# A change to a kernel

A Trainium2 kernel in raw Bass. Each change is traced through the code before it is run; then its result is given, and at the end why.

## The inputs

From the reference program:

~~~python
D_MODEL = 1024
BATCH = 1
SEQ = 256
DEPTH = 2
DN_ALPHA = (2.0 * DEPTH) ** 0.25
DN_BETA = (8.0 * DEPTH) ** -0.25
LN_EPS = 1e-5
NEG_INF = -1e30
D_FF = 256 * ((8 * D_MODEL // 3 + 255) // 256)
MACARON_WEIGHT = 0.5
CONV_CH = D_MODEL
CONV_WIDTH = 31
SSM_D_INNER = D_MODEL
SSM_HEAD_DIM = 64
SSM_HEADS = SSM_D_INNER // SSM_HEAD_DIM
SSM_GROUPS = 4
SSM_HEADS_PER_GROUP = SSM_HEADS // SSM_GROUPS
SSM_STATE = 128
SSM_CONV_WIDTH = 4
SSM_CHUNK = 256
SSM_CONV_DIM = SSM_D_INNER + 2 * SSM_GROUPS * SSM_STATE
NSA_HEAD_DIM = 64
NSA_HEADS = D_MODEL // NSA_HEAD_DIM
NSA_KV_HEADS = 4
NSA_GQA = NSA_HEADS // NSA_KV_HEADS
CMP_LEN = 32
CMP_STRIDE = 16
CMP_HIDDEN = 2 * NSA_HEAD_DIM
SEL_BLOCK = 64
N_SELECT = 16
WINDOW = 512
Q_BLOCK = 64
FORCED_SCORE = 1e4
ROPE_THETA = 10000.0
N_BRANCH = 3
A_IN = 2 * CONV_CH
B_IN = 2 * SSM_D_INNER + 2 * SSM_GROUPS * SSM_STATE + SSM_HEADS
C_IN = NSA_HEADS * NSA_HEAD_DIM + 6 * NSA_KV_HEADS * NSA_HEAD_DIM + 3 * NSA_HEADS
def setup_inputs(seed=0):
    out = dict(first_inputs(seed))
    for name, value in second_inputs(seed + 1).items():
        if name != "x":
            out[name + "_2"] = value
    return out
def setup_inputs(seed=0):
    import zlib
    import numpy as np
    out = dict(_drawn_inputs(seed))
    spreads = {}
    factors = {'ada_b': 8.0,
     'conv_a_b': 8.0,
     'norm_a_g': 8.0,
     'norm_a_b': 8.0,
     'ssm_conv_b': 8.0,
     'ssm_a_log': 2.668,
     'ssm_d': 6.433,
     'ssm_norm_w': 8.0,
     'cmp_pe_k': 8.0,
     'cmp_pe_v': 8.0,
     'cmp_k_w1': 8.0,
     'cmp_k_w2': 8.0,
     'cmp_v_w1': 4.925,
     'cmp_v_w2': 4.173,
     'norm_mix_2': 3.054,
     'att_q_norm_2': 8.0,
     'att_k_norm_2': 8.0,
     'att_sinks_2': 61.792,
     'm_head_norm_2': 7.019}
    for name, (base, spread) in spreads.items():
        noise = np.random.default_rng([zlib.crc32(name.encode()), seed]).standard_normal(out[name].shape)
        drawn = base * np.exp(spread * noise) if base else spread * noise
        out[name] = __import__('jax').numpy.asarray(drawn.astype(out[name].dtype))
    for name, factor in factors.items():
        out[name] = (out[name] * factor).astype(out[name].dtype)
    return out
~~~

## The kernel

This version passes the check below. Parts that the changes do not touch are left out, as marked.

~~~python
from contextlib import ExitStack
import numpy as np
import concourse.bass as bass
from concourse import mybir
F32 = mybir.dt.float32
F32R = mybir.dt.float32r
BF16 = mybir.dt.bfloat16
ALU = mybir.AluOpType
ACT = mybir.ActivationFunctionType
AX = mybir.AxisListType.X
P = 128
S = 256
D = 1024
ND = D // P
DEPTH = 2
RING = 9
HIGH = 3
FF = 2816
NF = FF // P
FF2 = 4096
NF2 = FF2 // P
TAPS_A, TAPS_B = 31, 4
NXB = 16
# ... lines 24 to 44 left out
C_ATT = C_SSM + 12
C_PC = C_ATT + 16
C_WO = C_PC + 8
C_FFN1 = C_WO + 8
N1 = C_FFN1 + 3 * NF
# ... lines 50 to 61 left out
N2 = E_FFN + 2 * NF2
def mix1(i):
    if i < C_CK:
        return i - C_MIX
    if i < C_PA:
# ... lines 67 to 72 stand in the diff
def gate_b(n):
    return C_SSM + 3 * (n // 2) + 2 * (n % 2)
def gate_c(n):
    return C_ATT + (n if n < 3 else 2 * n - 2)
# ... lines 77 to 83 stand in the diff
    for name, n in parts:
        out[name] = at
        at += n
    out["all"] = at
    return out
PAR1 = offsets([("ada_b", 72), ("ada_next", 16), ("ln_g", 24), ("ln_b", 24), ("aw", ND * TAPS_A), ("ab", 8), ("ag", 8), ("abb", 8),
                ("xw", NXB * TAPS_B), ("xb", NXB), ("nw", 8), ("dsk", 8), ("dtb", 1), ("alog", 1),
# ... lines 91 to 119 left out
    for par in range(2):
# ... lines 121 to 154 left out
class Modulation:
    def __init__(self, sem):
        self.landed = [sem(f"ada_landed{k}") for k in range(ND)]
# ... lines 158 to 163 left out
class Stream:
    def __init__(self, per_layer, landed, done, base=0):
        self.n, self.landed, self.done, self.base = per_layer, landed, done, base
    def first(self, l):
        return self.base + l * self.n
    def slot(self, l, i):
        return (self.first(l) + i) % RING
    def landed_value(self, l, i, rounds=0):
        return 16 * ((self.first(l) + i) // RING + 1 + rounds)
# ... lines 173 to 179 stand in the diff
    dtt=1, dttc=1, acs=1, acsc=1, xt=4, xdt=4, cb=4, cbm=4, bc=16, ee=16, arg=16, mm=16, yh=16, ysil=8, bnorm=8,
    cs=2, csr=2, cmx=2, cex=2, cp=2, ct=2, ptc=2, sc=16, nmx=16, ex=16, pr=16, tr=16, ptt=16, oc=4, vtt=2)
SIGNALS2 = dict(
    usq=16, uvar=2, usd=2, copied=11, hsq=4, hvar=9, hsd=9, qn=5, rotp=5, rope=5, dup=1,
    dupc=1, fexp=1, mt=1, rt=1, mtc=1, qk=4, qkm=4, bc=4, me=4, arg=4, ee=4, mm=4, num=4, absd=4, hh=4, hm=4,
    sc=4, nmx=4, ex=4, pr=4, tr=4, ptt=4, pv=4, oc=2, gcopy=8, outsg=1, outm=8, relu=NF2, hid=NF2, hidhi=NF2, hidlo=NF2, xres=8,
    umod=16, uhi=16, ulo=16, hi=2 * NF2 + MIX2, lo=NF2, lo_g=NF2 + MIX2, vtt=1, vtc=1)
SHARED = ("umod", "uhi", "ulo", "copied", "arg", "ee", "mm", "sc", "ex", "pr", "vtt")
# ... lines 188 to 191 left out
def memory(nc, ctx):
    def sb(name, n, dt=F32):
        return ctx.enter_context(nc.sbuf_tensor(name, [P, n], dt))
    def typed_twice(name, n):
        with nc.sbuf_tensor(name, [P, n], F32) as whole:
            pass
        return whole, sb(name + "_parts", n, F32R)
    m = Buffers()
    def tiles(a, n):
        return a.rearrange("p (n t) -> p n t", n=n)
    m.ring, m.low = typed_twice("ring", RING * 1024)
    m.high = sb("high", HIGH * 1024, F32R)
    h, hparts = typed_twice("h", ND * S)
    m.h, m.uhi = tiles(h[:], ND), tiles(hparts[:], ND)
    u, ulo = typed_twice("u", ND * S)
    m.u, m.ulo = tiles(u[:], ND), tiles(ulo[:], ND)
    eb = sb("eb", 2048)
    cmp_, cmp_parts = typed_twice("cmp", 2048)
    m.par2 = sb("par2", DEPTH * PAR2["all"])
    m.rs_h = sb("rs_h", S)
    m.entry = sb("entry", 96)
    m.ln_last = sb("ln_last", 16)
# ... lines 214 to 223 stand in the diff
    vt = sb("vt", 1024)
    gr = sb("gr", 512)
    vb = sb("vb", 1024)
    small = sb("small", 512)
    sg = sb("sg", 1024)
    st = sb("st", 512)
    m.con = sb("con", CON["all"])
    m.con_of = lambda name, n=P, at=0: m.con[:, CON[name] + at:CON[name] + at + n]
    m.conb = sb("conb", max(CON1["all"], CON2["all"]))
    m.par = sb("par", PAR1["all"])
    m.cvec = sb("cvec", 16)
    m.mod = sb("mod", 72)
    m.sc1 = sb("sc1", 24)
    m.raw = sb("raw", 24)
    m.raw_moved = sb("raw_moved", 16)
    m.zero = sb("zero", 512, BF16)
    m.eb, m.pt = eb, pt
    m.ada = [buf[:, k * 1024:(k + 1) * 1024] for buf, n in ((xc, 4), (z, 2), (qr, 2)) for k in range(n)]
# ... lines 242 to 245 left out
    m.uhi_ffn = tiles(acr[:], ND)
    m.sq = tiles(eb[:], ND)
    m.silu = tiles(pt[:, 0:768], 3)
    m.hid, m.hidlo = tiles(pt[:, 768:1536], 3), tiles(ptr[:, 768:1536], 3)
# ... lines 250 to 255 stand in the diff
    m.xdt = xp[:, 0:2048].rearrange("p (a f) -> p a f", a=2)
    m.yb = tiles(xp[:, 2048:4096], ND)
    m.xc = tiles(xc[:], NXB)
    m.pcmp = cmp_[:, 0:1024].rearrange("p (a h n) -> p a h n", a=2, h=16)
    m.ptc = cmp_[:, 1024:2048].rearrange("p (g t) -> p g t", g=4)
    m.z = tiles(z[:], ND)
    m.qr = tiles(qr[:], ND)
# ... lines 263 to 286 left out
    m.gate_a = tiles(pt[:, 2048:4096], ND)
    m.sq_a = m.gate_a
    m.gate_b_raw = [(kraw, sg)[n // 4][:, (n % 4) * S:(n % 4 + 1) * S] for n in range(8)]
    m.gate_b_halves = [tiles(kraw[:], 4), tiles(sg[:], 4)]
    m.gate_b = tiles(xc[:, 2048:4096], ND)
    m.gate_c = m.z
    m.gate2 = tiles(xp[:, 0:4096], 16)
# ... lines 294 to 299 left out
    m.mm = pt[:, 768:1536].rearrange("p (b t) -> p b t", b=2)
# ... lines 301 to 324 left out
    m.ps = ctx.enter_context(nc.psum_tensor("ps", [P, 8, 512], F32))
    return m
def chunk_of(m, i):
    at = ((m.first + i) % RING) * 1024
    return m.ring[:, at:at + 1024]
def chunk_tile(m, i, k, a=0, b=P):
    return chunk_of(m, i)[:, k * P + a:k * P + b]
def high_of(m, i):
    at = ((m.first + i) % HIGH) * 1024
    return m.high[:, at:at + 1024]
def low_of(m, i):
    at = ((m.first + i) % RING) * 1024
    return m.low[:, at:at + 1024]
def product3(mm, out, m, i, k, xh, xl, start, stop, cols=(0, P), **kw):
    a, b = k * P + cols[0], k * P + cols[1]
    hi, lo = high_of(m, i)[:, a:b], low_of(m, i)[:, a:b]
    mm(out, hi, xh, start=start, stop=False, **kw)
    mm(out, hi, xl, start=False, stop=False, **kw)
    return mm(out, lo, xh, start=False, stop=stop, **kw)
def two(ps, bank, a=0, n=256):
    return ps[:, bank, a:a + 2 * n].rearrange("p (n t) -> p n t", n=2)
def stream_weights(sp, m, source, stream):
    def load(c, it=0):
        src = source[bass.ds(c + it * RING, 1)].rearrange("a p n -> (a p) n")
        slot = stream.slot(0, c)
        sp.wait_ge(stream.done, stream.done_value(0, c - RING, it))
        sp.dma_start(m.ring[:, slot * 1024:(slot + 1) * 1024], src).then_inc(stream.landed[slot], 16)
# ... lines 352 to 360 left out
        last = mm(m.ps[:, 7, j:j + 1], m.ada_acc[:, j * P:(j + 1) * P], m.con_of("ones", 1), start=True, stop=True)
    last.then_inc(ada.columns, 1)
def modulation_rows(t, mm, m, ada, g):
    for k in range(ND):
        t.wait_ge(ada.landed[k], 16 * (g + 1))
# ... lines 366 to 371 left out
        last = nc.tensor.transpose(m.ps[:, 3, a * P:(a + 1) * P], m.ada_rows[:, a * P:(a + 1) * P], m.con_of("ident"))
    return last
def tensor1(nc, t, m, sem, stream, ada):
    ps, con = m.ps, m.con_of
    landed, done = stream.landed, stream.done
    mm = nc.tensor.matmul
    def layer(l):
        m.first = stream.first(l)
        at = lambda name, k: l * SIGNALS1[name] + k
        landed_at = lambda i, rounds=0: stream.landed_value(l, i, rounds)
        done_at = lambda i, rounds=0: stream.done_value(l, i, rounds)
        c1 = lambda name, n=P, at=0: m.conb[:, CON1[name] + at:CON1[name] + at + n]
        def low_made(i):
            if i < C_PA:
                t.wait_ge(sem["lo_g"], at("lo_g", NF + mix1(i) + 1))
            else:
                t.wait_ge(sem["lo_m"], at("lo_m", mix1(i) - FRONT + 1))
        def project(i, out):
            low_made(i)
            for k in range(ND):
                last = product3(mm, out, m, i, k, m.uhi[:, k], m.ulo[:, k], start=k == 0, stop=k == ND - 1)
# ... lines 393 to 403 left out
        def ffn(q, cb):
# ... lines 405 to 408 left out
            def up(i, f, fk):
                for c in range(2):
                    t.wait_ge(sem["lo"], at("lo", 2 * NF * q + 2 * fk + c + 1))
                    for k in range(ND):
                        last = product3(mm, ps[:, 4 + f % 3, c * S:(c + 1) * S], m, i + c, k, m.uhi_ffn[:, k], m.ulo[:, k],
                                        start=k == 0, stop=k == ND - 1)
                    last.then_inc(done, 1)
# ... lines 416 to 422 stand in the diff
                        if k == ND - 1:
                            last.then_inc(done, 1)
            def down(i, f, fk, last=False):
                t.wait_ge(sem["lo_g"], at("lo_g", q * (NF + FRONT) + fk + 1))
                t.wait_ge(sem["hidlo"], at("hidlo", q * NF + fk + 1))
                for n in range(ND):
                    x = product3(mm, ps[:, n // 2, (n % 2) * S:(n % 2 + 1) * S], m, i, n, m.hidhi[:, f % 3],
# ... lines 430 to 440 left out
            for f in range(19, NF):
# ... lines 442 to 447 left out
        unit = lambda j: 4 + j % 4
        j = 0
        for n in range(8):
            if n >= 4:
                t.wait_ge(sem["glu"], at("glu", n - 3))
            elif n == 3:
                t.wait_ge(sem["sg"], at("sg", 1))
            if n == 0:
                low_made(C_GLU + 1)
                for k in range(ND):
                    t.wait_ge(sem["ulo"], at("ulo", 8 + k + 1))
                    for c in range(2):
                        last = product3(mm, ps[:, unit(3 * c), c * S:(c + 1) * S], m, C_GLU + c, k, m.uhi[:, k], m.ulo[:, k],
# ... lines 461 to 510 left out
        def project_gate_a(n):
            if n == 0:
                t.wait_ge(sem["xconv"], at("xconv", NXB))
# ... lines 514 to 521 left out
        def out_product(i, out, src):
            t.wait_ge(landed[stream.slot(l, i)], landed_at(i))
            for k in range(ND):
                last = mm(out, chunk_tile(m, i, k), src[:, k], start=k == 0, stop=k == 7)
            last.then_inc(done, 1)
# ... lines 527 to 548 left out
        for b in range(2):
            t.wait_ge(sem["kpe"], at("kpe", b + 1))
            for c in range(2):
                i = C_CK + 2 * b + c
                t.wait_ge(landed[stream.slot(l, i)], landed_at(i))
# ... lines 554 to 614 left out
            t.wait_ge(sem["mm"], at("mm", h + 1))
# ... lines 616 to 620 left out
        for a in range(2):
            t.wait_ge(sem["xdt"], at("xdt", 2 * a + 2))
            for h in range(16):
                lo = 64 * (h % 2)
# ... lines 625 to 629 left out
        t.wait_ge(sem["outm"], at("outm", 3))
# ... lines 631 to 646 left out
        for h in range(16):
# ... lines 648 to 652 left out
            if h < 15:
                if r == 0:
                    if g == 0:
                        t.wait_ge(sem["csr"], at("csr", 2))
                    else:
                        t.wait_ge(sem["outm"], at("outm", 4 + g))
# ... lines 659 to 699 left out
        def scores(i):
# ... lines 701 to 704 left out
            for r in range(4):
                h = 4 * g + r
                lo = 64 * (h % 2)
                last = mm(score_view(ps, i, a)[:, place_of(r)], m.qr[lo:lo + 64, h // 2, a * P:(a + 1) * P],
                          m.kr[lo:lo + 64, b, g, 0:kl], start=True, stop=True)
# ... lines 710 to 720 left out
        def values(i2):
            g, a = i2 // 2, i2 % 2
            o = ps[:, 0, :].rearrange("p (i t) -> p i t", i=2)
            if a == 0:
                if g >= 1:
                    t.wait_ge(sem["oc"], at("oc", g))
# ... lines 727 to 737 left out
        def three_groups(n):
            i = C_PC + n
            t.wait_ge(landed[stream.slot(l, i)], landed_at(i))
            for k in range(6):
                mm(ps[:, 4 + n, 0:S], chunk_tile(m, i, k), m.oT[:, k], start=k == 0, stop=False)
        def last_group(n):
            i = C_PC + n
# ... lines 745 to 750 stand in the diff
        t.wait_ge(sem["outm"], at("outm", 8))
        t.wait_ge(sem["gcopy"], at("gcopy", 16))
        scores(0)
        scores(1)
# ... lines 755 to 759 left out
        for i in range(16):
# ... lines 761 to 767 left out
            elif i % 2 == 0 and i <= 10:
                t.wait_ge(sem["outm"], at("outm", 8 + i // 2))
                gate_product(2 + i // 2, 1)
            elif i % 2 == 1:
                if i <= 11:
                    t.wait_ge(sem["gcopy"], at("gcopy", 19 + i // 2))
                else:
                    t.wait_ge(sem["outm"], at("outm", 8 + i // 2))
                if i == 1:
                    t.wait_ge(sem["bnorm"], at("bnorm", 8))
                out_product(out_b(i // 2), ps[:, 1, 0:S], m.yb)
            if i == 14:
                t.wait_ge(sem["ex"], at("ex", 15))
                t.wait_ge(sem["oc"], at("oc", 3))
                three_groups(0)
            elif i == 15:
# ... lines 784 to 789 left out
        values(7)
        three_groups(3)
        t.wait_ge(sem["oc"], at("oc", 4))
        for n in range(4):
            last_group(n)
# ... lines 795 to 810 stand in the diff
        layer_norm((4,), m.h, m.u, 4, 5, ("resid", 16))
    for g in range(2):
        column_sums(t, mm, m, ada, g)
    for l in range(DEPTH):
        layer(l)
# ... lines 816 to 820 left out
def scalar1(nc, a, m, sem, stream, ada, par_source, aside, con_source, con_b, next_hi):
    ps, con = m.ps, m.con_of
    landed, done = stream.landed, stream.done
    act = nc.scalar.activation
    def layer(l):
        m.first = stream.first(l)
        at = lambda name, k: l * SIGNALS1[name] + k
        landed_at = lambda i, rounds=0: stream.landed_value(l, i, rounds)
        done_at = lambda i, rounds=0: stream.done_value(l, i, rounds)
        par = lambda name, at=0, n=1: m.par[:, PAR1[name] + at:PAR1[name] + at + n]
        bank = lambda j: 4 + j % 4
        def high(i, rounds=0):
            made = next_hi if i >= N1 and l == DEPTH - 1 else sem["hi"]
            act(high_of(m, i), chunk_of(m, i), ACT.Copy).then_inc(made, 1)
        def first_highs(cb):
            for i in range(cb, cb + HIGH):
                a.wait_ge(landed[stream.slot(l, i)], landed_at(i))
                high(i)
        def high_u(i, dst):
            for n in range(ND):
                a.wait_ge(sem["umod"], at("umod", 8 * i + n + 1))
                act(dst[:, n], m.u[:, n], ACT.Identity, bias=m.entry[:, 32 * i + 8 + n:32 * i + 9 + n])\
                    .then_inc(sem["uhi"], 1)
# ... lines 844 to 848 left out
        def later_high(i, rounds=0):
            a.wait_ge(landed[stream.slot(l, i)], landed_at(i, rounds))
            a.wait_ge(done, done_at(i - HIGH, rounds))
            high(i)
        def ffn(q, cb):
# ... lines 854 to 857 left out
            def hidden_high(f, fk):
                a.wait_ge(sem["hid"], at("hid", q * NF + fk + 1))
                act(m.hidhi[:, f % 3], m.hid[:, f % 3], ACT.Copy).then_inc(sem["hidhi"], 1)
# ... lines 861 to 895 left out
        for n in range(8):
# ... lines 897 to 901 left out
            if n == 0:
                a.wait_ge(ada.used, ND * (ada.group(l, 1) + 1))
                act(m.ada_rows, ps[:, 2, 0:S], ACT.Copy).then_inc(ada.rows, 1)
# ... lines 905 to 907 left out
        for n in range(8):
            later_high(C_XBC + 2 * n + 3)
            a.wait_ge(done, done_at(C_XBC + 2 * n + 1))
            act(m.xpad[:, 2 * n:2 * n + 2, TAPS_B - 1:], two(ps, bank(j)), ACT.Copy).then_inc(copied, 1)
            later_high(C_XBC + 2 * n + 4)
            j += 1
        for n in range(4):
            later_high(C_Z + 2 * n + 3)
            a.wait_ge(done, done_at(C_Z + 2 * n + 1))
            act(m.z[:, 2 * n:2 * n + 2], two(ps, bank(j)), ACT.Silu).then_inc(copied, 1)
# ... lines 918 to 924 left out
        for n in range(4):
            later_high(C_Q + 2 * n + 3)
            a.wait_ge(done, done_at(C_Q + 2 * n + 1))
            act(m.qr[:, 2 * n:2 * n + 2], two(ps, bank(j)), ACT.Copy, scale=0.125).then_inc(copied, 1)
# ... lines 929 to 947 left out
        for b in range(2):
            later_high(C_KS + 2 * b + 3)
            a.wait_ge(done, done_at(C_KS + 2 * b + 1))
            act(m.kraw[:, b], two(ps, bank(j)), ACT.Copy).then_inc(copied, 1)
# ... lines 952 to 955 left out
        for b in range(2):
            later_high(C_VS + 2 * b + 3)
            a.wait_ge(done, done_at(C_VS + 2 * b + 1))
            act(m.v_t[:, b], two(ps, bank(j)), ACT.Copy).then_inc(copied, 1)
# ... lines 960 to 967 left out
        def high_after(i, before):
            a.wait_ge(landed[stream.slot(l, i)], landed_at(i))
            a.wait_ge(done, done_at(before))
            high(i)
        def keep_gate_a(n):
# ... lines 973 to 975 left out
            act(m.gate_a[:, n], ps[:, 2 + n % 2, 0:S], ACT.Copy).then_inc(sem["gcopy"], 1)
        for n in range(NXB):
# ... lines 978 to 984 left out
            act(m.xc[:, n], m.xc[:, n], ACT.Silu).then_inc(sem["xsilu"], 1)
# ... lines 986 to 995 left out
        act(m.kcr, ps[:, bank(j), 0:60], ACT.Copy).then_inc(sem["kcr"], 1)
# ... lines 997 to 1007 left out
        act(m.decay_hi, ps[0:16, bank(j), S:2 * S], ACT.Copy).then_inc(sem["acsc"], 1)
# ... lines 1009 to 1018 left out
        for h in range(16):
# ... lines 1020 to 1027 left out
            if h % 2 == 1:
                n = h // 2
                a.wait_ge(done, done_at(gate_b(n)))
                act(m.gate_b_raw[n], ps[:, bank(s_unit + 2 + 8 * (h // 4) + (2 if n % 2 == 0 else 7 if h < 15 else 5)), 0:S],
                    ACT.Copy).then_inc(sem["gcopy"], 1)
                if n < 6:
                    high_after(gate_b(n + 2), gate_b(n))
                elif n == 6:
                    high_after(gate_c(0), gate_b(6))
                    high_after(gate_c(1), gate_b(6))
                else:
                    high_after(gate_c(2), gate_b(7))
        for k in range(2):
            a.wait_ge(sem["ct"], at("ct", k + 1))
            act(m.ptc[:, 2 * k:2 * k + 2], two(ps, bank(s_unit + 32 + k)), ACT.Copy).then_inc(sem["ptc"], 1)
# ... lines 1043 to 1058 left out
        def turned(i):
            k = (i // 2) % 2
            a.wait_ge(sem["tr"], at("tr", i + 1))
            if i >= 4:
                a.wait_ge(sem["pv"], at("pv", (i - 4) // 2 + 1))
            act(m.ptt[:, i % 4, 0:k + 1].rearrange("p k r q -> p k (r q)"), ps[:, 2:3 + k, :], ACT.Copy)\
# ... lines 1065 to 1071 stand in the diff
        exps(0)
        keep_gate(0, 1)
        keep_gate(1, 2)
        high_after(gate_c(3), gate_c(1))
        for i in range(16):
            if i + 1 < 16:
                exps(i + 1)
            if i % 2 == 0 and i <= 10:
                n = 2 + i // 2
                keep_gate(n, 1)
                if n < 6:
                    high_after(gate_c(n + 2), (gate_c(0), *(gate_c(k) for k in range(2, 5)))[n - 2])
                elif n == 7:
                    a.dma_start(m.h, aside).then_inc(sem["back"], 16)
# ... lines 1086 to 1096 stand in the diff
        ffn(1, C_FFN1)
        if l + 1 < DEPTH:
            a.wait_ge(sem["layer_done"], at("layer_done", 1))
            a.dma_start(m.par[:], par_source[l + 1]).then_inc(sem["par"], 16)
        squares(4, m.h, m.u, "cent", 24, 5)
    a.dma_start(m.par[:], par_source[0]).then_inc(sem["par"], 16)
    for l in range(DEPTH):
        layer(l)
def add_modulation(nc, v, m, ada, g, s, k):
    v.wait_ge(ada.landed[k], 16 * (g + 1))
# ... lines 1107 to 1110 left out
        last = nc.vector.tensor_scalar(m.ada_acc, m.ada[k], c, None, ALU.mult)
    else:
        last = nc.vector.scalar_tensor_tensor(m.ada_acc, m.ada[k], c, m.ada_acc, ALU.mult, ALU.add)
    last.then_inc(ada.used, 1)
    v.drain()
    if k == ND - 1:
        v.nop().then_inc(ada.summed, 1)
# ... lines 1118 to 1125 left out
    tt, ts = nc.vector.tensor_tensor, nc.vector.tensor_scalar
# ... lines 1127 to 1137 left out
def vector1(nc, v, m, sem, stream, ada, squared):
    ps, con = m.ps, m.con_of
    landed, done = stream.landed, stream.done
    tt, ts, stt = nc.vector.tensor_tensor, nc.vector.tensor_scalar, nc.vector.scalar_tensor_tensor
    def layer(l):
        m.first = stream.first(l)
        at = lambda name, k: l * SIGNALS1[name] + k
        landed_at = lambda i, rounds=0: stream.landed_value(l, i, rounds)
        done_at = lambda i, rounds=0: stream.done_value(l, i, rounds)
        par = lambda name, at=0, n=1: m.par[:, PAR1[name] + at:PAR1[name] + at + n]
        c1 = lambda name, n=P, at=0: m.conb[:, CON1[name] + at:CON1[name] + at + n]
        bank = lambda j: 4 + j % 4
        HIGHS = 3 * NF + MIX1
        def low(i, count):
            v.wait_ge(sem["hi"], at("hi", count))
            tt(low_of(m, i), chunk_of(m, i), high_of(m, i), ALU.subtract).then_inc(sem["lo"], 1)
# ... lines 1154 to 1159 left out
        def enter(i, src):
            for n in range(ND):
                stt(m.u[:, n], src[:, n], m.entry[:, 32 * i + n:32 * i + n + 1], m.rs_h[:], ALU.mult, ALU.mult)\
                    .then_inc(sem["umod"], 1)
                if n >= 1:
# ... lines 1165 to 1171 stand in the diff
        def whole_h(i):
            for n in range(ND):
                stt(m.h[:, n], m.h[:, n], m.entry[:, 32 * i + 16 + n:32 * i + 17 + n], m.rs_h[:], ALU.mult, ALU.mult)\
                    .then_inc(sem["whole"], 1)
        def residual(k0, i, place, ready, lows):
            v.wait_ge(sem["based"], at("based", i + 1))
            for n in range(ND):
                ready(n)
                lows(n)
                stt(m.h[:, n], place(n), gate(i, n), m.h[:, n], ALU.mult, ALU.add).then_inc(sem["resid"], 1)
        def centre(k, src, bank_, k0, dst=None):
            v.wait_ge(sem["mu"], at("mu", k + 1))
            for n in range(ND):
                tt((src if dst is None else dst)[:, n], src[:, n], ps[:, bank_, 0:S], ALU.subtract).then_inc(sem["cent"], 1)
        def inverse_root(k, rs=m.rs):
            v.wait_ge(sem["sd"], at("sd", k + 1))
            nc.vector.reciprocal(rs, m.sd)
            v.drain()
        def norm(at, bank_, dst=None):
            centre(at[0], m.h, bank_, 0, dst)
            inverse_root(at[1], m.rs_h[:])
        def low_mix(i):
            v.wait_ge(sem["hi"], at("hi", 3 * NF + mix1(i) + 1))
            tt(low_of(m, i), chunk_of(m, i), high_of(m, i), ALU.subtract).then_inc(sem["lo_m"], 1)
        def first_low(q, c):
            low((C_FFN0, C_FFN1, N1)[q] + c, (0, HIGHS, SIGNALS1["hi"])[q] + c + 1)
        def ffn(q, cb, keep, next_low):
            enter(2 * q, m.h)
            def hidden(f, fk):
                v.wait_ge(sem["silu"], at("silu", q * NF + fk + 1))
                b = 6 if isinstance(fk, int) and fk == 0 else 4 + f % 3
                tt(m.hid[:, f % 3], ps[:, b, S:2 * S], m.silu[:, f % 3], ALU.mult).then_inc(sem["hid"], 1)
            def hidden_low(f, fk):
                v.wait_ge(sem["hidhi"], at("hidhi", q * NF + fk + 1))
                tt(m.hidlo[:, f % 3], m.hid[:, f % 3], m.hidhi[:, f % 3], ALU.subtract)\
# ... lines 1207 to 1233 left out
            def ready(n):
                if n in (0, 2, 4):
                    v.wait_ge(sem["pairs"], at("pairs", 3 * q + n // 2 + 1))
                elif n == 6:
                    v.wait_ge(done, done_at(cb + 65))
# ... lines 1239 to 1245 left out
            v.wait_ge(sem["par"], at("par", 16))
# ... lines 1247 to 1256 left out
        def mix_group(it, k, bank_):
# ... lines 1258 to 1262 left out
            v.wait_ge(ada.landed[k], 16 * (g + 1))
# ... lines 1264 to 1268 left out
        def keep_last():
# ... lines 1270 to 1274 left out
            v.nop().then_inc(sem["layer_done"], 1)
# ... lines 1276 to 1291 left out
        def conv(dst, src, w, b, taps, lo, bank_, signal, beside=lambda k: None):
# ... lines 1293 to 1368 left out
        def add_branch(branch, n, y, chunk):
# ... lines 1370 to 1375 left out
            tt(m.merged[:, n], m.merged[:, n], g, ALU.add).then_inc(sem["outm"], 1)
        def first_branch(n, chunk, b):
            v.wait_ge(done, done_at(chunk))
            tt(m.merged[:, n], ps[:, b, 0:S], m.gate_a[:, n], ALU.mult).then_inc(sem["outm"], 1)
# ... lines 1380 to 1429 left out
        def compressed_maxima():
# ... lines 1431 to 1434 left out
            for a in range(2):
                p = m.pcmp[:, a, :, 0:CMP]
                tt(p, p, wide(m.cst[:, 0, a], 16, CMP), ALU.subtract).then_inc(sem["cmx"], 1)
# ... lines 1438 to 1456 left out
        for h in range(16):
# ... lines 1458 to 1461 left out
            tt(m.mm[:, h % 2], m.ee[:, h % 2], m.cbm[:, g % 2], ALU.mult).then_inc(sem["mm"], 1)
# ... lines 1463 to 1471 left out
            elif h == 3:
                affine(nc, v, m, 2, par("ln_g", 8, 8), par("ln_b", 8, 8))
            elif h == 4:
                compressed_factors()
            elif h == 6:
# ... lines 1477 to 1479 left out
            if h in (2, 4, 6, 8, 10, 12):
                low_mix(gate_b(h // 2 + 1))
            elif h == 14:
                low_mix(gate_c(0))
                low_mix(gate_c(1))
        skip_and_gate(6, 8)
        low_mix(gate_c(2))
# ... lines 1487 to 1494 left out
        def weights(i):
# ... lines 1496 to 1501 left out
            ff = f.rearrange("p (q i) -> p q i", q=2)
            tt(ff, ff, gate, ALU.mult)
            v.drain()
            for r in range(4):
# ... lines 1506 to 1511 stand in the diff
        for n in range(ND):
            stt(m.yb[:, n], m.yb[:, n], par("nw", n), m.rs, ALU.mult, ALU.mult).then_inc(sem["bnorm"], 1)
        for i in range(16):
            weights(i)
            if i + 2 < 16:
                maxima(i + 2)
            if i == 0:
                low_mix(gate_c(3))
            elif i in (1, 3, 5, 7):
# ... lines 1521 to 1536 stand in the diff
    for g in range(2):
        for k in range(ND):
            add_modulation(nc, v, m, ada, g, g, k)
        keep_columns(nc, v, m, ada, g)
    v.wait_ge(sem["par"], 16)
    tt(m.mod[:, 0:16], m.raw[:, 8:24], m.par[:, PAR1["ada_b"]:PAR1["ada_b"] + 16], ALU.add)
# ... lines 1543 to 1546 left out
    for n in range(ND):
        stt(m.h[:, n], m.h[:, n], m.ln_last[:, n:n + 1], m.rs_h[:], ALU.mult, ALU.mult).then_inc(sem["whole"], 1)
# ... lines 1549 to 1551 left out
def gpsimd1(nc, g, m, sem, stream, ada, ada_source):
    def load(group, k):
        g.dma_start(m.ada[k], ada_source[bass.ds(group * ND + k, 1)].rearrange("a p n -> (a p) n"))\
            .then_inc(ada.landed[k], 16)
# ... lines 1556 to 1558 left out
    for k in range(ND):
        g.dma_start(m.ada[k], ada_source[k]).then_inc(ada.landed[k], 16)
    for k in range(ND):
        g.wait_ge(ada.used, k + 1)
        g.dma_start(m.ada[k], ada_source[ND + k]).then_inc(ada.landed[k], 16)
    def layer(l):
        m.first = stream.first(l)
        at = lambda name, k: l * SIGNALS1[name] + k
        def low(i):
            g.wait_ge(sem["hi"], at("hi", 3 * NF + mix1(i) + 1))
            nc.gpsimd.tensor_tensor(low_of(m, i), chunk_of(m, i), high_of(m, i), ALU.subtract)\
                .then_inc(sem["lo_g"], 1)
        def low_down(i, q, fk):
            g.wait_ge(sem["hi"], at("hi", (3 * NF + MIX1) * q + (3 * NF if i == (C_FFN0, C_FFN1)[q] + 65 else 3 * fk + 5)))
            nc.gpsimd.tensor_tensor(low_of(m, i), chunk_of(m, i), high_of(m, i), ALU.subtract)\
                .then_inc(sem["lo_g"], 1)
# ... lines 1575 to 1593 left out
        def load_late(k):
# ... lines 1595 to 1598 left out
            g.dma_start(m.ada_late[k], ada_source[third * ND + k]).then_inc(ada.landed[k], 16)
# ... lines 1600 to 1616 left out
        g.wait_ge(sem["umod"], at("umod", 17))
# ... lines 1618 to 1621 left out
    tt, ts, stt = nc.vector.tensor_tensor, nc.vector.tensor_scalar, nc.vector.scalar_tensor_tensor
# ... lines 1623 to 1639 left out
def tensor2(nc, t, m, sem, stream, pairs, con_b):
    ps, con = m.ps, m.con_of
    landed, done = stream.landed, stream.done
    mm = nc.tensor.matmul
    def layer(l):
        m.first = stream.first(l)
        at = lambda name, k: at2(l, name, k)
        landed_at = lambda i, rounds=0: stream.landed_value(l, i, rounds)
        done_at = lambda i, rounds=0: stream.done_value(l, i, rounds)
        c2 = lambda name, n=P, at=0: m.conb[:, CON2[name] + at:CON2[name] + at + n]
        unit = lambda j: 4 + j % 4
        def project(i, out):
            t.wait_ge(sem["lo_g"], at("lo_g", i + 1))
# ... lines 1653 to 1662 left out
        def pair(i, j):
# ... lines 1664 to 1666 left out
        t.wait_ge(sem["lo_g"], at("lo_g", E_Q + 2))
        for k in range(ND):
            t.wait_ge(sem["ulo"], at("ulo", k + 1))
# ... lines 1670 to 1745 left out
        def scores(i):
# ... lines 1747 to 1749 left out
            for r in range(4):
                lo = 64 * (r % 2)
# ... lines 1752 to 1796 left out
        def scale_side(h):
            lo = 64 * (h % 2)
# ... lines 1799 to 1810 left out
            t.wait_ge(sem["mm"], at("mm", h + 1))
# ... lines 1812 to 1820 left out
        def branch(k4):
# ... lines 1822 to 1826 left out
            else:
                t.wait_ge(sem["outm"], at("outm", k4 - 3))
            i = E_BR + k4
            t.wait_ge(landed[stream.slot(l, i)], landed_at(i))
# ... lines 1831 to 1842 left out
        t.wait_ge(sem["oc"], at("oc", 2))
# ... lines 1844 to 1861 left out
        t.wait_ge(sem["outm"], at("outm", 8))
        for q in range(4):
            for c in range(2):
                i = E_OUT + 2 * q + c
                t.wait_ge(landed[stream.slot(l, i)], landed_at(i))
# ... lines 1867 to 1875 left out
        def up(i, f, fk):
            t.wait_ge(sem["lo"], at("lo", fk + 1))
# ... lines 1878 to 1881 left out
        def down(i, f, fk, last=False):
            t.wait_ge(sem["lo_g"], at("lo_g", MIX2 + fk + 1))
# ... lines 1884 to 1890 left out
        t.wait_ge(sem["lo"], at("lo", 1))
        for k in range(ND):
            t.wait_ge(sem["ulo"], at("ulo", 8 + k + 1))
# ... lines 1894 to 1906 left out
def scalar2(nc, a, m, sem, stream, whole):
    ps, con = m.ps, m.con_of
    landed, done = stream.landed, stream.done
    act = nc.scalar.activation
    def layer(l):
        m.first = stream.first(l)
        at = lambda name, k: at2(l, name, k)
        landed_at = lambda i, rounds=0: stream.landed_value(l, i, rounds)
        done_at = lambda i, rounds=0: stream.done_value(l, i, rounds)
        par = lambda name, at=0, n=1: m.par2[:, l * PAR2["all"] + PAR2[name] + at:l * PAR2["all"] + PAR2[name] + at + n]
        bank = lambda j: 4 + j % 4
        def high(i):
            act(high_of(m, i), chunk_of(m, i), ACT.Copy).then_inc(sem["hi"], 1)
        def later_high(i, rounds=0):
            a.wait_ge(landed[stream.slot(l, i)], landed_at(i, rounds))
            a.wait_ge(done, done_at(i - HIGH, rounds))
            high(i)
# ... lines 1924 to 1934 left out
        def high_u(i, dst):
            for n in range(ND):
                a.wait_ge(sem["umod"], at("umod", 8 * i + n + 1))
                act(dst[:, n], m.u[:, n], ACT.Copy).then_inc(sem["uhi"], 1)
# ... lines 1939 to 1965 left out
        act(m.va_t, ps[:, bank(j), 0:S], ACT.Copy).then_inc(copied, 1)
        later_high(E_V + 3)
        j += 1
        def value_copy(q, j):
            later_high(E_VM + 2 * q + 3)
            a.wait_ge(done, done_at(E_VM + 2 * q + 1))
            act(m.vm_t[:, q], two(ps, bank(j)), ACT.Copy).then_inc(copied, 1)
# ... lines 1973 to 1976 left out
        def pair_copy(i, dst, b):
            later_high(i + 3)
            a.wait_ge(done, done_at(i + 1))
            act(dst, two(ps, b), ACT.Copy).then_inc(copied, 1)
# ... lines 1981 to 1989 left out
        def output_gate(q, b):
            later_high(E_OM + 2 * q + 3)
            a.wait_ge(done, done_at(E_OM + 2 * q + 1))
            act(m.om[:, 2 * q:2 * q + 2], two(ps, b), ACT.Sigmoid).then_inc(copied, 1)
# ... lines 1994 to 2001 left out
        def gate_copy(k, bank_):
# ... lines 2003 to 2005 left out
            act(m.gate2[:, 2 * k:2 * k + 2], two(ps, bank_), ACT.Copy).then_inc(sem["gcopy"], 1)
# ... lines 2007 to 2010 left out
        act(m.ka, two(ps, bank(20)), ACT.Copy).then_inc(sem["dupc"], 1)
# ... lines 2012 to 2024 left out
        def heads_out(g):
            a.wait_ge(sem["pv"], at("pv", 2 * g + 2))
            act(m.att[:, 2 * g:2 * g + 2], two(ps, g), ACT.Copy).then_inc(sem["oc"], 1)
# ... lines 2028 to 2066 left out
        for i in range(E_FFN, E_FFN + HIGH):
            a.wait_ge(landed[stream.slot(l, i)], landed_at(i))
# ... lines 2069 to 2074 left out
        def hidden_high(f, fk):
            a.wait_ge(sem["hid"], at("hid", fk + 1))
            act(m.hidhi[:, f % 3], m.hid[:, f % 3], ACT.Copy).then_inc(sem["hidhi"], 1)
# ... lines 2078 to 2097 left out
def vector2(nc, v, m, sem, stream, pairs, con_b):
    ps, con = m.ps, m.con_of
    landed, done = stream.landed, stream.done
    tt, ts, stt = nc.vector.tensor_tensor, nc.vector.tensor_scalar, nc.vector.scalar_tensor_tensor
    def layer(l):
        m.first = stream.first(l)
        at = lambda name, k: at2(l, name, k)
        landed_at = lambda i, rounds=0: stream.landed_value(l, i, rounds)
        done_at = lambda i, rounds=0: stream.done_value(l, i, rounds)
        par = lambda name, at=0, n=1: m.par2[:, l * PAR2["all"] + PAR2[name] + at:l * PAR2["all"] + PAR2[name] + at + n]
        c2 = lambda name, n=P, at=0: m.conb[:, CON2[name] + at:CON2[name] + at + n]
        bank = lambda j: 4 + j % 4
        def rms(k, gain, uhi):
# ... lines 2111 to 2113 left out
            for n in range(ND):
                stt(m.u[:, n], m.h[:, n], par(gain, n), m.rs, ALU.mult, ALU.mult).then_inc(sem["umod"], 1)
# ... lines 2116 to 2118 left out
        def low_u(k, n, uhi):
            v.wait_ge(sem["uhi"], at("uhi", 8 * k + n + 1))
            tt(m.ulo[:, n], m.u[:, n], uhi[:, n], ALU.subtract).then_inc(sem["ulo"], 1)
# ... lines 2122 to 2137 left out
        tt(w(6), w(5), w(2), ALU.subtract).then_inc(sem["mt"], 1)
# ... lines 2139 to 2158 left out
        def maxima(i):
# ... lines 2160 to 2175 left out
            v.nop().then_inc(sem["nmx"], 1)
# ... lines 2177 to 2213 left out
            tt(m.mm[:, h % 2], m.ee[:, h % 2], m.qkm[:, h % 2], ALU.mult).then_inc(sem["mm"], 1)
# ... lines 2215 to 2226 left out
        for b in range(2):
            for q in range(4):
# ... lines 2229 to 2238 left out
                last.then_inc(sem["outm"], 1)
                j += 1
        def low(i, count):
            v.wait_ge(sem["hi"], at("hi", MIX2 + count))
            tt(low_of(m, i), chunk_of(m, i), high_of(m, i), ALU.subtract).then_inc(sem["lo"], 1)
# ... lines 2244 to 2269 left out
        for q in range(4):
# ... lines 2271 to 2274 left out
            tt(m.h[:, 2 * q:2 * q + 2], two(ps, q), m.h[:, 2 * q:2 * q + 2], ALU.add).then_inc(sem["xres"], 1)
    for l in range(DEPTH):
        layer(l)
def gpsimd2(nc, g, m, sem, stream):
    def layer(l):
        m.first = stream.first(l)
        at = lambda name, k: at2(l, name, k)
        def low_down(i, count):
            g.wait_ge(sem["hi"], at("hi", MIX2 + count))
            nc.gpsimd.tensor_tensor(low_of(m, i), chunk_of(m, i), high_of(m, i), ALU.subtract)\
                .then_inc(sem["lo_g"], 1)
        for i in range(MIX2):
            g.wait_ge(sem["hi"], at("hi", i + 1))
            nc.gpsimd.tensor_tensor(low_of(m, i), chunk_of(m, i), high_of(m, i), ALU.subtract)\
                .then_inc(sem["lo_g"], 1)
# ... lines 2290 to 2298 left out
def build(nc, x, c, con, con1, con2, stream1, ada_w, stream2, par1, par2, aside, out):
    with ExitStack() as ctx:
        m = memory(nc, ctx)
        sem = lambda name: ctx.enter_context(nc.semaphore(name))
        sem1 = {name: sem("a_" + name) for name in SIGNALS1}
        first = Stream(N1, [sem(f"landed{s}") for s in range(RING)], sem("done"))
# ... lines 2305 to 2307 left out
        inputs, ready, silu_c, stored, con_b = sem("inputs"), sem("ready"), sem("silu_c"), sem("stored"), sem("con_b")
# ... lines 2309 to 2324 left out
        def _(t):
            t.wait_ge(inputs, 80)
            t.wait_ge(ready, 2)
            t.nop().then_inc(first.done, RING)
# ... lines 2329 to 2331 left out
        def _(a):
            a.wait_ge(inputs, 80)
            nc.scalar.activation(m.cvec[:, 0:8], m.cvec[:, 8:16], ACT.Silu).then_inc(silu_c, 1)
            scalar1(nc, a, m, sem1, first, ada, par1, aside, con2, con_b, sem2["hi"])
            scalar2(nc, a, m, sem2, second, sem1["whole"])
        @block.vector
        def _(v):
# ... lines 2339 to 2345 left out
            nc.vector.memset(m.vb, 0.0).then_inc(ready, 2)
# ... lines 2347 to 2481 left out
~~~

## The check

Each version is built for the chip and then run in the instruction-level simulator with its race detector on. The run must end, and the outputs must be finite and agree with the reference within bounds. A version can fail by a data race, a semaphore race, a deadlock, NaN or inf, wrong values, a read of memory that it has not written, or a refusal by the build. The simulator fills memory that was never written with NaN and refuses most reads of bytes that still belong to an earlier tile. The race detector takes semaphore waits and drains, with what follows from them, as order. Queue order serves between TensorE's matmuls and transposes, except in the row-tile case below; on another engine it does not order a compute instruction's write after an earlier compute instruction's read, whatever the distance. It also counts as data races, when nothing orders them, two engines on one PSUM bank and 32-partition quadrant, reads included; two matmuls from different row tiles of one tiling mode into one bank and quadrant; and two Pool instructions in which different Q7 cores both read or both write the same 16 partitions, the cores being counted from each operand's start partition. A wait on an engine's compute instruction covers its earlier compute instructions. Most reads of SBUF or PSUM bytes last written under another tensor's name are refused, padding included.

## Change 1, to the kernel above

~~~diff
--- before.py
+++ after.py
@@ -67,6 +67,8 @@
         return C_CK - C_MIX + [gate_a(n) for n in (6, 7)].index(i)
     if i < C_ATT:
         return FRONT + [gate_b(n) for n in range(8)].index(i)
+    if i >= C_PC:
+        return FRONT + 16 + i - C_SPLIT
     return FRONT + 8 + [gate_c(n) for n in range(8)].index(i)
 def gate_a(n):
     return C_GA + n + (4 if n >= 6 else 0)
@@ -77,7 +79,9 @@
 def out_b(n):
     return C_ATT + (2 * n + 3 if n < 6 else n + 8)
 FRONT = C_CK - C_MIX + 2
-MIX1 = FRONT + 16
+C_SPLIT = C_PC + 4
+SPLIT = C_FFN1 - C_SPLIT
+MIX1 = FRONT + 16 + SPLIT
 MIX2 = E_BR
 def offsets(parts):
     at, out = 0, {}
@@ -173,7 +177,7 @@
     def done_value(self, l, i, rounds=0):
         return self.first(l) + i + 1 + RING + rounds * RING
 SIGNALS1 = dict(
-    layer_done=1, par=16, umod=24, uhi=24, ulo=24, hi=6 * NF + MIX1, lo=4 * NF, lo_m=MIX1 - FRONT, lo_g=2 * NF + FRONT,
+    layer_done=1, par=16, umod=24, uhi=36, ulo=36, hi=6 * NF + MIX1, lo=4 * NF, lo_m=MIX1 - FRONT, lo_g=2 * NF + FRONT,
     aside=16, back=16, whole=24, based=3, pairs=6, silu=2 * NF, hid=2 * NF, hidhi=2 * NF, hidlo=2 * NF, resid=24, mu=4, cent=32,
     sq=40, var=5, sd=5, sg=8, glu=8, copied=23, aconv=8, xconv=16, xsilu=16, kpe=2, rotp=12, rope=12,
     gelu=1, kc1=1, kcr=1, kc2=1, kcmp=1, vb=1, vbc=1, anrs=8, anorm=8, pv=8, outsg=3, gcopy=24, outm=24, dtexp=1, dtv=1,
@@ -214,10 +218,10 @@
     pt, ptr = typed_twice("pt", 4096)
     ap_ = sb("ap", ND * (S + TAPS_A - 1))
     ac, acr = typed_twice("ac", ND * S)
-    xp = sb("xp", NXB * (S + TAPS_B - 1))
-    xc = sb("xc", NXB * S)
+    xp, xp_parts = typed_twice("xp", NXB * (S + TAPS_B - 1))
+    xc, xc_parts = typed_twice("xc", NXB * S)
     z = sb("z", ND * S)
-    qr = sb("qr", ND * S)
+    qr, qr_parts = typed_twice("qr", ND * S)
     kv, kvr = typed_twice("kv", 2048)
     kraw = sb("kraw", 1024)
     kr = sb("kr", 2048)
@@ -250,6 +254,8 @@
     m.hidhi = tiles(ptr[:, 1536:2304], 3)
     m.apad = tiles(ap_[:], ND)
     m.merged = tiles(ap_[:, 0:ND * S], ND)
+    m.oT_hi, m.oT_lo = tiles(xp_parts[:, 0:2048], ND), tiles(qr_parts[:], ND)
+    m.merged_hi, m.merged_lo = tiles(xp_parts[:, 2048:4096], ND), tiles(xc_parts[:, 0:2048], ND)
     m.ac = tiles(ac[:], ND)
     m.oT = m.ac
     m.xpad = tiles(xp[:], NXB)
@@ -416,7 +422,7 @@
             def up_first(i):
                 t.wait_ge(sem["lo"], at("lo", 2 * NF * q + 2))
                 for k in range(ND):
-                    t.wait_ge(sem["ulo"], at("ulo", 16 * q + k + 1))
+                    t.wait_ge(sem["ulo"], at("ulo", 28 * q + k + 1))
                     for c in range(2):
                         last = product3(mm, ps[:, 4 + 2 * c, c * S:(c + 1) * S], m, i + c, k, m.uhi_ffn[:, k], m.ulo[:, k],
                                         start=k == 0, stop=k == ND - 1, skip_group_check=True)
@@ -745,6 +751,13 @@
             for k in range(6, ND):
                 last = mm(ps[:, 4 + n, 0:S], chunk_tile(m, i, k), m.oT[:, k], start=False, stop=k == ND - 1)
             last.then_inc(done, 1)
+        def split_output(i, out, xh, xl, ready):
+            t.wait_ge(sem["lo_m"], at("lo_m", mix1(i) - FRONT + 1))
+            for k in range(ND):
+                if ready is not None:
+                    t.wait_ge(sem["ulo"], at("ulo", ready(k)))
+                last = product3(mm, out, m, i, k, xh[:, k], xl[:, k], start=k == 0, stop=k == ND - 1)
+            last.then_inc(done, 1)
         def gate_product(n, bank):
             project(gate_c(n), ps[:, bank, 0:S]).then_inc(done, 1)
         t.wait_ge(sem["ptc"], at("ptc", 2))
@@ -795,16 +808,14 @@
         j = 4
         for n in range(4, 8):
             t.wait_ge(sem["outm"], at("outm", 13 + n))
-            out_product(C_PC + n, ps[:, unit(j), 0:S], m.oT)
+            split_output(C_PC + n, ps[:, unit(j), 0:S], m.oT_hi, m.oT_lo, (lambda k: 16 + k // 2 + 1) if n == 4 else None)
             j += 1
-        t.wait_ge(sem["outm"], at("outm", 24))
         for n in range(8):
-            if n >= 4:
+            if n < 4:
+                t.wait_ge(sem["outm"], at("outm", 21 + n))
+            else:
                 t.wait_ge(sem["resid"], at("resid", 5 + n))
-            t.wait_ge(landed[stream.slot(l, C_WO + n)], landed_at(C_WO + n))
-            for k in range(ND):
-                last = mm(ps[:, unit(j), 0:S], chunk_tile(m, C_WO + n, k), m.merged[:, k], start=k == 0, stop=k == 7)
-            last.then_inc(done, 1)
+            split_output(C_WO + n, ps[:, unit(j), 0:S], m.merged_hi, m.merged_lo, (lambda k: 20 + k + 1) if n == 0 else None)
             j += 1
         layer_norm((3,), m.h, m.u, 0, 1, ("resid", 8))
         ffn(1, C_FFN1)
@@ -1065,7 +1076,12 @@
                 .then_inc(sem["ptt"], 1)
         def heads_out(g):
             a.wait_ge(sem["pv"], at("pv", 2 * g + 2))
-            act(m.oT[:, 2 * g:2 * g + 2], two(ps, 0), ACT.Copy).then_inc(sem["oc"], 1)
+            act(m.oT[:, 2 * g:2 * g + 2], two(ps, 0), ACT.Copy)
+            act(m.oT_hi[:, 2 * g:2 * g + 2], two(ps, 0), ACT.Copy).then_inc(sem["uhi"], 1)
+            a.nop().then_inc(sem["oc"], 1)
+        def merged_high(n):
+            a.wait_ge(sem["outm"], at("outm", 16 + n + 1))
+            act(m.merged_hi[:, n], m.merged[:, n], ACT.Copy).then_inc(sem["uhi"], 1)
         def keep_gate(n, bank_):
             a.wait_ge(done, done_at(gate_c(n)))
             act(m.gate_c[:, n], ps[:, bank_, 0:S], ACT.Copy).then_inc(sem["gcopy"], 1)
@@ -1086,11 +1102,20 @@
             turned(i)
             if i % 4 == 0 and i:
                 heads_out(i // 4 - 1)
+            if i in (12, 13, 14):
+                high_after(C_SPLIT + i - 12, gate_c(i - 7))
         heads_out(3)
         a.drain()
         act(m.gate_c[:], m.gate_c[:], ACT.Sigmoid).then_inc(sem["outsg"], 1)
         whole_h(1)
-        first_highs(C_FFN1)
+        for n in range(4):
+            merged_high(n)
+        for n in range(4, 8):
+            if n < 7:
+                later_high(C_SPLIT + n - 1)
+            merged_high(n)
+        for i in range(C_SPLIT + 6, C_FFN1 + HIGH):
+            later_high(i)
         if l == DEPTH - 1:
             a.dma_start(m.conb[:, 0:CON2["all"]], con_source).then_inc(con_b, 16)
         squares(3, m.h, m.u, "cent", 16, 1)
@@ -1165,7 +1190,7 @@
                     low_of_u(i, n - 1)
             low_of_u(i, ND - 1)
         def low_of_u(i, n):
-            v.wait_ge(sem["uhi"], at("uhi", 8 * i + n + 1))
+            v.wait_ge(sem["uhi"], at("uhi", (0, 8, 28)[i] + n + 1))
             hi = (m.uhi if i == 1 else m.uhi_ffn)[:, n]
             stt(m.ulo[:, n], m.u[:, n], m.entry[:, 32 * i + 8 + n:32 * i + 9 + n], hi, ALU.add, ALU.subtract)\
                 .then_inc(sem["ulo"], 1)
@@ -1506,6 +1531,13 @@
                 p = m.e[:, i % 2, r, 0:P * (a + 1)]
                 last = ts(p, p, f[:, r:r + 1], None, ALU.mult)
             last.then_inc(sem["pr"], 1)
+        def heads_low(g):
+            v.wait_ge(sem["uhi"], at("uhi", 16 + g + 1))
+            pair = slice(2 * g, 2 * g + 2)
+            tt(m.oT_lo[:, pair], m.oT[:, pair], m.oT_hi[:, pair], ALU.subtract).then_inc(sem["ulo"], 1)
+        def merged_low(n):
+            v.wait_ge(sem["uhi"], at("uhi", 20 + n + 1))
+            tt(m.merged_lo[:, n], m.merged[:, n], m.merged_hi[:, n], ALU.subtract).then_inc(sem["ulo"], 1)
         maxima(0)
         maxima(1)
         inverse_root(2)
@@ -1521,16 +1553,31 @@
                 low_mix(gate_c(4 + i // 2))
             if i % 2 == 1:
                 add_branch(1, i // 2, ps[:, 1, 0:S], out_b(i // 2))
+            if i in (6, 10, 14):
+                heads_low(i // 4 - 1)
+            if i in (13, 14, 15):
+                low_mix(C_SPLIT + i - 13)
         j = 0
         v.wait_ge(sem["back"], at("back", 16))
         whole_h(1)
+        heads_low(3)
         for n in range(8):
             add_branch(2, n, ps[:, bank(j), 0:S], C_PC + n)
+            if n >= 1:
+                merged_low(n - 1)
+            if n == 7:
+                merged_low(7)
+            if n >= 4:
+                low_mix(C_SPLIT + n - 1)
             j += 1
         def lows(n):
-            if n in (3, 4, 6):
-                first_low(1, (3, 4, 6).index(n))
+            if n >= 1:
+                if n < 6:
+                    low_mix(C_SPLIT + 6 + n)
+                else:
+                    first_low(1, n - 6)
         residual(8, 1, lambda n: ps[:, bank(8 + n), 0:S], lambda n: v.wait_ge(done, done_at(C_WO + n)), lows)
+        first_low(1, 2)
         norm((2, 3), 0)
         ffn(1, C_FFN1, keep_last, (lambda c: first_low(2, c)) if l + 1 < DEPTH else (lambda c: None))
         norm((3, 4), 4)
~~~

### Trace

1. The diff, hunk by hunk.
- `mix1`: chunks from `C_SPLIT` map to `FRONT + 16 + i - C_SPLIT`.
- `C_SPLIT = C_PC + 4`, `SPLIT = 12`; `MIX1` grows by 12, and with it `hi`, `lo_m`, `HIGHS`.
- `SIGNALS1`: `uhi`, `ulo` go from 24 to 36.
- `xp`, `xc`, `qr` get F32R aliases through `typed_twice`.
- New views: `oT_hi` = xp_parts[0:2048], `merged_hi` = xp_parts[2048:4096], `oT_lo` = qr_parts, `merged_lo` = xc_parts[0:2048].
- `up_first`: `ulo` base `28 * q`.
- `split_output`: three-product matmul with `lo_m` and `ulo` waits.
- Tensor: chunks C_PC+4..7 and C_WO+0..7 use it; `outm` 24 becomes `outm` 21+n.
- Scalar `heads_out`: second copy of bank 0 into `oT_hi` (incrementing `uhi`), `oc` moved to a nop; new `merged_high`.
- Scalar: highs of the 12 split chunks; `first_highs(C_FFN1)` replaced by `later_high`.
- Vector `low_of_u`: `uhi` bases (0, 8, 28).
- Vector: `heads_low`, `merged_low`, `low_mix` of split chunks, `first_low(1, ·)` moved.

2. Counts of `uhi` and `ulo` per layer. Scalar: 8 + 8 (`high_u` 0, 1), 4 from `heads_out` (17..20), 8 from `merged_high` (21..28), 8 from `high_u(2)` (29..36). `heads_low(g)` waits 17+g, `merged_low(n)` waits 21+n, `low_of_u(2, n)` waits 29+n. Vector `ulo`: 17..20 from `heads_low` 0..3, 21..28 from `merged_low`, 29..36 after. Tensor waits `16 + k // 2 + 1` = 17,17,18,…,20 and `20 + k + 1` = 21..28; `28 * q + k + 1` = 29.. for q=1. The totals are 36 and each semaphore has one incrementing engine.

3. Counts of `hi` and `lo_m`. The highs C_SPLIT+0..2 are issued at i = 12, 13, 14, after the last `gate_c` high (n=5, i=6). Then `later_high(C_SPLIT + n - 1)` for n=4..6 gives +3..+5, and `range(C_SPLIT + 6, C_FFN1 + HIGH)` gives +6..+11 and three FFN chunks. So 12 split highs in order, at counts `3*NF + FRONT + 16 + 1..12`, matching `low_mix`. Vector lows: +0..+2 (i=13..15), +3..+6 (n=4..7), +7..+11 (`lows` n=1..5); 12 in order, matching `lo_m`. `first_low(1, c)` waits `HIGHS + c + 1`, the three FFN highs.

4. High slots. The lines that fix `m.first` modulo 3 do not matter for relative slots: gate_c(5,6,7) = C_ATT+8, +10, +12, C_SPLIT = C_ATT+20. Modulo 3 relative to C_ATT: 2, 1, 0 and 20, 21, 22 give 2, 0, 1. C_SPLIT overwrites the slot of gate_c(5) and waits for it. C_SPLIT+1 takes slot 0, held by gate_c(7), but waits `done_at(gate_c(6))`. Is gate_c(7) covered? `keep_gate(7, 1)` at i=10 (n = 2+5) waits `done_at(gate_c(7))` on the scalar queue before i=13. The vector read of that high precedes `lo_m`, which precedes the product. Closed by `keep_gate`.

5. Can the new waits form a cycle? `high_after(C_SPLIT+2)` at scalar i=14 needs chunk C_ATT+22 landed, so `done` for C_ATT+13 = out_b(5), issued at tensor i=11; available. `later_high(C_SPLIT+3)` needs done(C_SPLIT), which needs `ulo` 20 and `outm` 17; vector gives `heads_low(3)` and `add_branch(2, 0)` before any wait on that high. `merged_low(n-1)` waits `merged_high(n-1)`, which waits `outm` 16+n, already incremented. At vector n=7: `add_branch` needs done(C_SPLIT+3), whose low came at n=4. `low_mix(C_SPLIT+6)` needs done(+3). W_o chunk 0 needs +4's low (n=5) and `ulo` 28. In `residual`, `ready(n)` precedes `lows(n)`: low +6+n needs done(+3+n) = C_WO+n-1, met; C_WO+n+1 = +5+n had its low one trip earlier. `first_low(1, 0)` at n=6 needs done(C_WO+5). No cycle among the printed lines.

6. PSUM banks of W_o. j=8+n gives bank 4+n for n<4, last read by `add_branch(2, 4+n)`, whose `outm` count is 21+n. The wait `outm` 21+n matches.

7. `heads_out` and `oc`. New code:
`act(m.oT[...], two(ps, 0), ACT.Copy)` with no increment, `act(m.oT_hi[...], two(ps, 0), ACT.Copy).then_inc(sem["uhi"], 1)`, then `a.nop().then_inc(sem["oc"], 1)`. No `a.drain()` stands between. Before the change `oc` sat on the copy itself.
The Trainium skill, PSUM — Partial Sum Buffer, states that a nop is a sequencer instruction that waits only for earlier instructions to be dispatched, so an increment on a trailing nop is not a completion signal. The kernel's other nop signal that is printed whole, in `add_modulation`, has `v.drain()` before it; this one does not.
Who waits on `oc`? `values(i2)`: `if g >= 1: t.wait_ge(sem["oc"], at("oc", g))`, then matmuls into `o = ps[:, 0, :]`. For g=1, tensor writes bank 0 after `oc` 1, while the two scalar reads of bank 0 in `heads_out(0)` may still run.
Does another wait cover them? `heads_out(0)` is issued at scalar i=4, after `turned(4)`. Later scalar signals are `ex` from `exps(6)` at i=5, `ptt` 6 from `turned(5)`, `gcopy` from `keep_gate(5)` at i=6. `values(2)` consumes score units 4 and 5, so it plausibly waits for `ptt` up to 6, from `turned(5)`, which follows `heads_out(0)` and would cover it; but unit 4 alone needs only `ptt` 5, which precedes it. Those lines (727 to 737) are left out.

8. The printed end of the loop. `three_groups(0)` at tensor i=14 waits `ex` 15 and `oc` 3, reading `oT[0:6]`. `ex` 15 is `exps(14)` at scalar i=13, after `heads_out(2)` at i=12; this covers the copy. The last group: `t.wait_ge(sem["oc"], at("oc", 4))`, then `last_group(n)` reads `m.oT[:, 6]` and `m.oT[:, 7]`. These are written by `heads_out(3)`, issued after the scalar loop. The tensor waits before it: `values(7)` produces `pv` 8, which `heads_out(3)` itself waits on, so nothing before `values(7)` can cover it. Between `values(7)` and the read stand `three_groups(3)` (a `landed` wait) and `oc` 4; the printed `last_group` has no wait, with at most one line unprinted. The `a.drain()` comes after the nop. So the write of `oT[6:8]` and the matmul read are ordered only by the nop's increment, which is not order: a read-after-write race in SBUF in layer 0.

9. Remaining accesses. `heads_low(g)` waits `uhi` on the second copy, which covers the first. `oT_lo` overwrites `qr` tiles 2g, 2g+1, read by `scores` of group g, which precede `pv` 2g+2 on TensorE; covered through `uhi`. `merged_hi` overwrites `yb`, last read by out_b(7), covered by `outm` 17. `oT_hi` overwrites `xdt` and `merged_lo` overwrites `xc[0:8]`; their last readers are left out. Each new name is written before its first read. F32R outputs of `act` and `tt` have the form of `high` and `low_mix`; the aliases add no space.

10. Weighing. Counts, slots, banks and aliases close. The one fault is `oc` on an undrained nop: possibly met first on bank 0 in `values(2)`, and on the printed lines certainly at `last_group(0)` reading `oT[6:8]`. Between ScalarE's write and TensorE's read the race detector accepts only waits and drains, with what follows from them, as order, so a data race is expected.

Verdict before the run: it fails with a data race (chance of passing: 10 in 100).

### Result

The version failed with a data race.

~~~text
RaceCondition: Single-core race (core 0)
READ(ac) without proper synchronization with prior op WRITE(ac) which is Activation instruction #465, but this READ is only synchronized with Activation instructions through #464.
Prior Instruction I-15672 : ACT Activation wait:S[a_pv]>=8 out=[dt.float32@ac_set+1536:[[2048, 128], [1, 512]]] in=[dt.float32@ps_set:[[4096, 128], [1, 512]], 0, 1, 0] func=ActivationFunctionType.Copy 
Current Instruction I-4203 :  PE Matmult wait:S[a_oc]>=4 out=[dt.float32@ps_set+2048:[[4096, 128], [1, 256]]] in=[dt.float32@ac_set+1536:[[2048, 128], [1, 256]], dt.float32@ring_set+768:[[9216, 128], [1, 128]]] start_tensor_calc=False stop_tensor_calc=False tile_size=(128, 128) tile_position=(0, 0) 
~~~

## Trying a fix

Steps 7 and 8 found it. I-15672, waiting for `a_pv` 8, is the copy of `heads_out(3)` into `ac` at 1536 = 6 * 256, `oT[6]`; I-4203, waiting for `a_oc` 4, is the matmul of `last_group(0)` into bank 4. The nop needs a drain before it.

~~~diff
--- before.py
+++ after.py
@@ -1079,4 +1079,5 @@
             act(m.oT[:, 2 * g:2 * g + 2], two(ps, 0), ACT.Copy)
             act(m.oT_hi[:, 2 * g:2 * g + 2], two(ps, 0), ACT.Copy).then_inc(sem["uhi"], 1)
+            a.drain()
             a.nop().then_inc(sem["oc"], 1)
         def merged_high(n):
~~~

The drain completes both reads of bank 0 and both writes before `oc` rises, so `values` and `last_group` are ordered at every g. No count, address or wait changes, and the drain waits on no other engine, so it adds no cycle. The remaining risk is a second fault in the left-out lines: a last reader of `xdt`, `xc` or `qr` under the new views, or a read under another tensor's name. That weighs moderately. Chance of passing: 77 in 100.

The patched version passed the check.

The run confirms that the drain orders `oc` behind both copies, and that no second fault shows in the simulator; the patched version was not run on a chip. It cures the fault and keeps the whole change. It gives up letting later ScalarE instructions start beside the copies. Instead, the two copies could trade places with `oc` on the `oT` copy, if `heads_low` then waited for `oc` g+1.

## Why change 1 failed

The rule comes from the Trainium skill, PSUM — Partial Sum Buffer: a nop waits only for earlier instructions to be dispatched, so an increment on it signals no completion. Before the change the same tensor lines were protected by `oc` sitting on the `oT` copy itself. By that page a chip could read stale `oT[:, 6]` too (not run).

The trace in hindsight. The forecast made before the first run was right, by the right cause: step 7 found the undrained nop and step 8 decided it on the last trip. One aside in step 7 is false: `add_modulation` does not hold the only other nop signal printed whole, since `t.nop().then_inc(first.done, RING)` in `build` is printed too and has no drain, though no matmul is printed before it in that block. Step 7 rested on the left-out body of `values`, and its remark on `ptt` 6 was a guess; the message reports no race on bank 0 first, so an unprinted wait likely covers it. Step 8 allowed for one unprinted line in `last_group`, but there is none: its first two lines are printed and the other three stand in the diff, so the missing wait could be read off the page. Step 9 left the last readers of `xdt` and `xc[0:8]` open; the patched version keeps those views unchanged and passed, which settles the doubt for the simulator.

To carry over. When a change moves a semaphore increment from an engine instruction to a trailing `nop`, check for a drain before the nop, then list every waiter and test each trip, above all the last, where a later signal of that engine may be missing that would cover the write.
